# A change to a kernel

A Trainium2 kernel in Tile. Each change is traced through the code before it is run; then its result is given, and at the end why.

## The reference

~~~python
import math
import jax, jax.numpy as jnp
from jax import lax
import numpy as np
D_MODEL = 2048
BATCH = 1
SEQ = 256
DEPTH = 1
N_META = 16
N_HEADS = 8
N_KV_HEADS = 2
HEAD_DIM = 128
ATTN_WIDTH = N_HEADS * HEAD_DIM
KV_WIDTH = N_KV_HEADS * HEAD_DIM
N_IDX_HEADS = 16
IDX_DIM = 64
TOPK_MAX = 256
CONV_WIDTH = D_MODEL // 2
CONV_K = 3
D_FF = 5632
ROPE_THETA = 500000.0
ROT_DIV = 4
Q_BLOCK = 128
EPS = 1e-6
kernel_name = "hybrid_dsa_shortconv_macaron_block"
SPLITS = [ATTN_WIDTH, KV_WIDTH, KV_WIDTH, N_IDX_HEADS * IDX_DIM, IDX_DIM, N_IDX_HEADS,
          CONV_WIDTH, CONV_WIDTH, CONV_WIDTH, D_MODEL, D_MODEL]
IN_COLS = int(sum(SPLITS))
SPLIT_POINTS = [int(v) for v in np.cumsum(SPLITS)[:-1]]
def rms_norm(x, g):
    xf = x.astype(jnp.float32)
    y = xf * lax.rsqrt(jnp.mean(xf * xf, axis=-1, keepdims=True) + EPS)
    return (y * g.astype(jnp.float32)).astype(x.dtype)
def swiglu(x, w_gate, w_up, w_down):
    return (jax.nn.silu(x @ w_gate) * (x @ w_up)) @ w_down
def rope_tables(n_pos, rot_dim):
    inv = ROPE_THETA ** (-jnp.arange(0, rot_dim, 2, dtype=jnp.float32) / rot_dim)
    ang = jnp.arange(n_pos, dtype=jnp.float32)[:, None] * inv[None, :]
    return jnp.cos(ang), jnp.sin(ang)
def partial_rope(x, cos, sin):
    half = cos.shape[-1]
    rot = 2 * half
    x1 = x[..., :half].astype(jnp.float32)
    x2 = x[..., half:rot].astype(jnp.float32)
    c = cos[None, :, None, :]
    s = sin[None, :, None, :]
    r1 = (x1 * c - x2 * s).astype(x.dtype)
    r2 = (x2 * c + x1 * s).astype(x.dtype)
    return jnp.concatenate([r1, r2, x[..., rot:]], axis=-1)
def causal_depthwise_conv(x, w, b):
    y = lax.conv_general_dilated(
        x, w[:, None, :].astype(x.dtype), window_strides=(1,),
        padding=[(CONV_K - 1, 0)], dimension_numbers=('NWC', 'WIO', 'NWC'),
        feature_group_count=x.shape[-1])
    return y + b.astype(x.dtype)
def dsa_sparse_attention(q, k, v, q_idx, k_idx, w_idx, k_sel):
    B, T = q.shape[0], q.shape[1]
    n_blk = -(-T // Q_BLOCK)
    Tp = n_blk * Q_BLOCK
    pad = Tp - T
    rep = N_HEADS // N_KV_HEADS
    def to_blocks(a):
        a = jnp.pad(a, [(0, 0), (0, pad)] + [(0, 0)] * (a.ndim - 2))
        return jnp.moveaxis(a.reshape((B, n_blk, Q_BLOCK) + a.shape[2:]), 1, 0)
    qpos = jnp.arange(Tp, dtype=jnp.int32).reshape(n_blk, Q_BLOCK)
    kpos = jnp.arange(T, dtype=jnp.int32)
    def block(args):
        qb, qib, wb, pb = args
        causal = kpos[None, :] <= pb[:, None]
        dots = jnp.einsum('bqhd,bsd->bqhs', qib, k_idx)
        isc = jnp.einsum('bqhs,bqh->bqs', jax.nn.relu(dots), wb).astype(jnp.float32)
        isc = jnp.where(causal[None], isc, -jnp.inf)
        _, sel = lax.top_k(isc, k_sel)
        valid = sel <= pb[None, :, None]
        ks = jax.vmap(lambda a, i: a[i])(k, sel)
        vs = jax.vmap(lambda a, i: a[i])(v, sel)
        qg = qb.reshape(B, Q_BLOCK, N_KV_HEADS, rep, HEAD_DIM)
        s = jnp.einsum('bqgrd,bqkgd->bqgrk', qg, ks).astype(jnp.float32) * (HEAD_DIM ** -0.5)
        s = jnp.where(valid[:, :, None, None, :], s, -jnp.inf)
        p = jax.nn.softmax(s, axis=-1).astype(vs.dtype)
        o = jnp.einsum('bqgrk,bqkgd->bqgrd', p, vs)
        return o.reshape(B, Q_BLOCK, ATTN_WIDTH)
    out = lax.map(block, (to_blocks(q), to_blocks(q_idx), to_blocks(w_idx), qpos))
    out = jnp.moveaxis(out, 0, 1).reshape(B, Tp, ATTN_WIDTH)[:, :T]
    return out
def setup_inputs(seed: int = 0) -> dict:
    key = jax.random.key(seed)
    ks = jax.random.split(key, 20)
    f32 = jnp.float32
    def w(k, shape, fan_in):
        return jax.random.normal(k, shape, f32) * (fan_in ** -0.5)
    def gain(k, shape):
        return 1.0 + 0.02 * jax.random.normal(k, shape, f32)
    L = DEPTH
    return {
        "x": jax.random.normal(ks[0], (BATCH, SEQ, D_MODEL), f32),
        "meta_tokens": jax.random.normal(ks[1], (N_META, D_MODEL), f32),
        "ffn1_norm_g": gain(ks[2], (L, D_MODEL)),
        "ffn1_w_gate": w(ks[3], (L, D_MODEL, D_FF), D_MODEL),
        "ffn1_w_up": w(ks[4], (L, D_MODEL, D_FF), D_MODEL),
        "ffn1_w_down": w(ks[5], (L, D_FF, D_MODEL), D_FF),
        "mix_norm_g": gain(ks[6], (L, D_MODEL)),
        "w_in": w(ks[7], (L, D_MODEL, IN_COLS), D_MODEL),
        "q_norm_g": gain(ks[8], (L, HEAD_DIM)),
        "k_norm_g": gain(ks[9], (L, HEAD_DIM)),
        "conv_w": w(ks[10], (L, CONV_K, CONV_WIDTH), CONV_K),
        "conv_b": 0.01 * jax.random.normal(ks[11], (L, CONV_WIDTH), f32),
        "w_attn_branch": w(ks[12], (L, ATTN_WIDTH, D_MODEL), ATTN_WIDTH),
        "w_conv_branch": w(ks[13], (L, CONV_WIDTH, D_MODEL), CONV_WIDTH),
        "w_out": w(ks[14], (L, D_MODEL, D_MODEL), D_MODEL),
        "ffn2_norm_g": gain(ks[15], (L, D_MODEL)),
        "ffn2_w_gate": w(ks[16], (L, D_MODEL, D_FF), D_MODEL),
        "ffn2_w_up": w(ks[17], (L, D_MODEL, D_FF), D_MODEL),
        "ffn2_w_down": w(ks[18], (L, D_FF, D_MODEL), D_FF),
    }
def reference(x, meta_tokens, ffn1_norm_g, ffn1_w_gate, ffn1_w_up, ffn1_w_down,
              mix_norm_g, w_in, q_norm_g, k_norm_g, conv_w, conv_b,
              w_attn_branch, w_conv_branch, w_out,
              ffn2_norm_g, ffn2_w_gate, ffn2_w_up, ffn2_w_down):
    B, S, D = x.shape
    meta = jnp.broadcast_to(meta_tokens[None].astype(x.dtype), (B, N_META, D))
    h = jnp.concatenate([meta, x], axis=1)
    T = h.shape[1]
    k_sel = min(TOPK_MAX, S // 4)
    cos_a, sin_a = rope_tables(T, HEAD_DIM // ROT_DIV)
    cos_i, sin_i = rope_tables(T, IDX_DIM // ROT_DIV)
    for l in range(DEPTH):
        u = rms_norm(h, ffn1_norm_g[l])
        h = h + 0.5 * swiglu(u, ffn1_w_gate[l], ffn1_w_up[l], ffn1_w_down[l])
        u = rms_norm(h, mix_norm_g[l])
        z = u @ w_in[l]
        q, k, v, qi, ki, wi, xc, gate_b, gate_c, ga, gc = jnp.split(z, SPLIT_POINTS, axis=-1)
        q = partial_rope(rms_norm(q.reshape(B, T, N_HEADS, HEAD_DIM), q_norm_g[l]), cos_a, sin_a)
        k = partial_rope(rms_norm(k.reshape(B, T, N_KV_HEADS, HEAD_DIM), k_norm_g[l]), cos_a, sin_a)
        v = v.reshape(B, T, N_KV_HEADS, HEAD_DIM)
        qi = partial_rope(qi.reshape(B, T, N_IDX_HEADS, IDX_DIM), cos_i, sin_i)
        ki = partial_rope(ki.reshape(B, T, 1, IDX_DIM), cos_i, sin_i)[:, :, 0]
        y_attn = dsa_sparse_attention(q, k, v, qi, ki, wi, k_sel) @ w_attn_branch[l]
        y_conv = (gate_b * causal_depthwise_conv(gate_c * xc, conv_w[l], conv_b[l])) @ w_conv_branch[l]
        merged = jax.nn.sigmoid(ga) * y_attn + jax.nn.sigmoid(gc) * y_conv
        h = h + merged @ w_out[l]
        u = rms_norm(h, ffn2_norm_g[l])
        h = h + 0.5 * swiglu(u, ffn2_w_gate[l], ffn2_w_up[l], ffn2_w_down[l])
    return h[:, N_META:]
_drawn_inputs = setup_inputs
def setup_inputs(seed=0):
    import zlib
    import numpy as np
    out = dict(_drawn_inputs(seed))
    spreads = {}
    factors = {'ffn1_norm_g': 4.243,
     'q_norm_g': 84.061,
     'k_norm_g': 27.85,
     'conv_b': 48.138,
     'ffn2_norm_g': 7.819}
    for name, (base, spread) in spreads.items():
        noise = np.random.default_rng([zlib.crc32(name.encode()), seed]).standard_normal(out[name].shape)
        drawn = base * np.exp(spread * noise) if base else spread * noise
        out[name] = __import__('jax').numpy.asarray(drawn.astype(out[name].dtype))
    for name, factor in factors.items():
        out[name] = (out[name] * factor).astype(out[name].dtype)
    return out
~~~

## The kernel

This version passes the check below. Parts that the changes do not touch are left out, as marked.

~~~python
from contextlib import ExitStack
import numpy as np
import concourse.bass as bass
import concourse.tile as tile
from concourse import mybir
from concourse._compat import with_exitstack
F32 = mybir.dt.float32
F32R = mybir.dt.float32r
AF = mybir.ActivationFunctionType
ALU = mybir.AluOpType
AX = mybir.AxisListType
P = 128
D = 2048
KD = D // P
FF = 5632
NF = FF // P
FHALF = NF // 2
SEQ = 256
META = 16
T = META + SEQ
H = 8
G = 2
HD = 128
# ... lines 24 to 26 left out
KC = CW // P
# ... lines 28 to 35 left out
SEEN = [META, META + P, T]
NKW = DI + HI
SMALL = 3 * KD + 3 * KC + KC + 2 * HD
ROPE = 2 * 16 + 2 * 8
MM_BUFS = 4
RAW_BUFS = 3
SPLIT_BUFS = 4
AHEAD = 3
NT = SEQ // P
# ... lines 45 to 60 stand in the diff
SUB = 1024
RAW = 2048
class Stream:
    def __init__(self, nc, raw_pool, split_pool):
        self.nc = nc
        self.raw_pools, self.raw_bufs, self.n_raw = [raw_pool], RAW_BUFS, 0
        self.split_pools, self.ahead, self.n_tiles = [split_pool], AHEAD, 0
# ... lines 68 to 74 stand in the diff
    def add(self, src, n, width):
        per = min(SUB // width, SUB // P)
        g = len(self.loads)
        self.loads.append((src, n * width))
        for k in range(0, n, per):
            self.subs.append((g, "raw", k * width, min(per, n - k), width))
    def add_pair(self, src, kind):
        if kind == "C":
# ... lines 83 to 92 stand in the diff
        self.split_pools, self.ahead = [split_pool] + self.split_pools * 2, AHEAD + 2
        self.n_raw = self.n_tiles = 0
        self.sum_pool = sum_pool
    def load(self, upto):
        while self.n_loaded < min(upto, len(self.loads)):
            src, n = self.loads[self.n_loaded]
            pool = self.raw_pools[self.n_raw % len(self.raw_pools)]
            self.n_raw += 1
            raw = pool.tile([P, RAW], F32, name="raw")
# ... lines 102 to 155 stand in the diff
        self.waiting.append((max(self.at + lag - 1, least), fn))
    def early(self, fn, lag=1, least=0):
        self.first.append((max(self.at + lag - 1, least), fn))
    def run(self, queue, upto):
        due = sorted((w for w in queue if w[0] <= upto), key=lambda w: w[0])
        queue[:] = [w for w in queue if w[0] > upto]
        for _, fn in due:
            fn()
    def next(self):
        if not self.blocks:
            self.run(self.first, self.at)
            if self.steps:
                self.steps.pop(0)()
            self.split(self.at + 1 + self.ahead)
            self.run(self.waiting, self.at)
            self.blocks = self.ready.pop(self.at)
            self.at += 1
        return self.blocks.pop(0)
    def some(self, most):
        out = [self.next()]
        while self.blocks and len(out) < most:
            out.append(self.blocks.pop(0))
# ... lines 178 to 181 left out
    def flush(self):
        while self.first or self.waiting:
            at = min(w[0] for w in self.first + self.waiting)
            self.run(self.first, at)
            self.run(self.waiting, at)
# ... lines 187 to 208 left out
):
    nc = tc.nc
    const = ctx.enter_context(tc.tile_pool(name="const", bufs=1))
    raw_pool = ctx.enter_context(tc.tile_pool(name="rawp", bufs=RAW_BUFS))
    split_pool = ctx.enter_context(tc.tile_pool(name="splitp", bufs=SPLIT_BUFS))
    tmp = ctx.enter_context(tc.tile_pool(name="tmp", bufs=2))
    hold = ExitStack()
    hp = hold.enter_context(tc.tile_pool(name="hp", bufs=1, side="right"))
    before = ExitStack()
    psum = before.enter_context(tc.tile_pool(name="psum", bufs=MM_BUFS, space=bass.MemoryType.PSUM))
    ctx.enter_context(tc.manual_schedule())
    st = Stream(nc, raw_pool, split_pool)
    def chunks(src, i0, i1, width=P):
        for i in range(i0, i1):
            st.add(src[i], RAW // width, width)
    def ffn_chunks(wgu, wd, skip=0):
        for c in range(2):
            chunks(wgu, max(skip, c * 2 * FHALF), (c + 1) * 2 * FHALF)
            chunks(wd, c * FHALF, (c + 1) * FHALF)
    for a, b in ((0, 512), (512, 1024), (1024, RAW)):
        st.add(wgu1[0, :, a:b], (b - a) // P, P)
    ffn_chunks(wgu1, wd1, 1)
    chunks(wk, 0, G)
    st.add(wkw, KD, NKW)
    chunks(wv, 0, G)
    chunks(wqi, 0, 8, 512)
    chunks(wq, 0, 8, 512)
    chunks(wcv, 0, 3 * KC)
    chunks(wgc, 0, KD * 3 // 2)
    chunks(wga, 0, KD * 3 // 2)
# ... lines 239 to 245 stand in the diff
    h = hp.tile([P, KD, T], F32, name="h")
    flat = const.tile([P, KD * 2 * PITCH], F32R, name="act")
    act = flat.rearrange("p (k i t) -> p k i t", i=2, t=PITCH)
    ssq = [const.tile([P, T], F32, name=f"ssq{i}") for i in range(2)]
    R = const.tile([P, T], F32, name="R")
    rcol = const.tile([P, 6], F32, name="rcol")
    small = const.tile([P, SMALL], F32, name="small")
    rope = const.tile([P, 3, ROPE], F32, name="rope")
# ... lines 254 to 259 stand in the diff
    nc.scalar.dma_start(small, small_in)
    nc.scalar.activation(rcol, ones[:, :6], AF.Copy)
    def load_h(k0, k1):
        nc.sync.dma_start(h[:, k0:k1, :], h_in[:, k0:k1, :])
    load_h(0, 2)
# ... lines 265 to 281 left out
    def aux_tile(name="aux"):
        return psum.tile([P, 2, 512], F32, name=name, tag="aux", bufs=2)
    def mac(ps, whi, wlo, xhi, xlo, first, last):
        nc.tensor.matmul(ps, whi, xhi, start=first, stop=False)
        nc.tensor.matmul(ps, whi, xlo, start=False, stop=False)
        nc.tensor.matmul(ps, wlo, xhi, start=False, stop=last)
    def fmajor(ps, xhi, xlo, n):
        for k in range(n):
            whi, wlo = st.next()
            mac(ps, whi, wlo, xhi(k), xlo(k), k == 0, k == n - 1)
    def paired(ps, x, n, group=8):
        k = 0
        while k < n:
            blocks = st.some(min(group, n - k))
            for i, (whi, wlo) in enumerate(blocks, k):
                nc.tensor.matmul(ps.rearrange("p (a t) -> p a t", a=2), whi, x(i), start=i == 0, stop=False)
            for i, (whi, wlo) in enumerate(blocks, k):
                nc.tensor.matmul(ps[:, :SEQ], wlo, x(i)[:, 0, :], start=False, stop=i == n - 1)
            k += len(blocks)
    def joined(out, ps):
        u = tmp.tile([P, T], F32, name="u", tag="sq")[:, :SEQ]
        nc.scalar.activation(u, ps[:, SEQ:], AF.Copy)
        nc.vector.tensor_add(out, ps[:, :SEQ], u)
    def add_to(x, ps, scale, pairs):
        n = x.shape[1]
        nc.vector.scalar_tensor_tensor(x, ps[:, :n], scale, x, op0=ALU.mult, op1=ALU.add)
        if pairs:
            u = tmp.tile([P, T], F32, name="u", tag="sq")[:, :SEQ]
            nc.scalar.activation(u, ps[:, SEQ:], AF.Copy, scale=scale)
            nc.vector.tensor_add(x, x, u)
    def split_into(hi, lo, src):
        nc.scalar.activation(hi, src, AF.Copy)
        nc.vector.tensor_sub(lo, src, hi.bitcast(F32))
# ... lines 315 to 318 left out
    def next_act(d, gain, c0, at):
        x = h[:, d, c0:]
        g = gain[:, d : d + 1]
        hi, lo = (f(d, c0) for f in parts(at))
        nc.scalar.activation(hi, x, AF.Copy, scale=g)
        nc.vector.scalar_tensor_tensor(lo, x, g, hi.bitcast(F32), op0=ALU.mult, op1=ALU.subtract)
    def square(d, c0, act=True):
        x = h[:, d, c0:]
        to = ssq[d % 2][:, c0:]
# ... lines 328 to 349 left out
    def norm(c0, lag, ps, columns=False):
        box = {}
        def total():
            nc.vector.tensor_add(ssq[0][:, c0:], ssq[0][:, c0:], ssq[1][:, c0:])
# ... lines 354 to 372 left out
    def start_tiles(n, xhi, xlo):
        two = [aux_tile(f"start{i}") for i in range(2)]
        four = [two[i // 2][:, i % 2, :] for i in range(4)]
# ... lines 376 to 381 left out
    def ffn(c0, at, done, wait):
        n = T - c0
        a_hi, a_lo = parts(at)
        with tc.tile_pool(name=f"ffn{c0}", bufs=2, reuse_waits="tile") as fp:
            mid = fp.tile([P, FHALF, 2, PITCH], F32R, name="mid", bufs=1)
# ... lines 387 to 399 left out
            least = st.at + wait + 1
            for c in range(2):
                for f in range(FHALF):
                    box = {}
                    side = int(c == 0 and f < 2)
                    if side:
                        if f == 0:
                            four = start_tiles(n, xhi, xlo)
                        pg, pu = four[2 * f : 2 * f + 2]
# ... lines 409 to 416 left out
                    st.later(lambda f=f, box=box: split_into(i_hi[:, f, :], i_lo[:, f, :], box["v"]), 2 + side, least + 2)
                for d in range(KD):
                    pd = mm_tile("pd")
                    fmajor(pd[:, :n], lambda k: i_hi[:, k, :], lambda k: i_lo[:, k, :], FHALF)
                    st.later(lambda d=d, pd=pd: add_to(h[:, d, c0:], pd, 0.5, False))
                    if c == 1:
                        done(d)
    for d in range(KD):
# ... lines 425 to 435 left out
        elif d == 3:
# ... lines 437 to 439 left out
        elif d == 7:
            st.split(4)
    def done1(d):
        st.later(lambda: (next_act(d, gains[1], 0, LATER), square(d, 0)), 2)
    ffn(0, LATER, done1, 10)
    with ExitStack() as mix:
        a_hi, a_lo = parts(LATER)
        mp = mix.enter_context(tc.tile_pool(name="mix", bufs=1, reuse_waits="tile"))
        mw = mix.enter_context(tc.tile_pool(name="mixw", bufs=2, reuse_waits="tile"))
        R2 = mp.tile([P, T], F32, name="R2")
        wide2.append(R2)
        zz = [mp.tile([P, 1024], F32, name=f"zz{j}", tag=f"zz{j}") for j in range(2)]
        qiT = mp.tile([P, 8, SEQ], F32, name="qiT", tag="tA")
        qT = mp.tile([P, H, SEQ], F32, name="qT", tag="tB")
        ys = mp.tile([P, H, 2, SEQ], F32R, name="ys")
        cs = [mp.tile([P, KC // 2, 2, SEQ], F32R, name=f"cs{i}", tag=f"c{i}") for i in range(2)]
        vt = [mp.tile([P, G * HD], F32, name=f"vt{j}") for j in range(3)]
        kT = mp.tile([P, G, T], F32, name="kT")
        kiT = mp.tile([P, T], F32, name="kiT")
        acc = [mp.tile([P, T], F32, name=f"acc{j}") for j in range(2)]
        zk = [mp.tile([P, G * HD + NKW], F32, name=f"zk{j}") for j in range(3)]
        def tokens(ps_of, tts):
            k = 0
            while k < KD:
                blocks = [st.next()] + st.rest()
                for j in tts:
                    t0, n = TT[j]
                    for i, (whi, wlo) in enumerate(blocks):
# ... lines 468 to 475 left out
        def squares(ss, z, nh):
            for i in range(nh):
                junk = mw.tile([P, HD], F32, name="junk", bufs=1)[: z.shape[0]]
                nc.scalar.activation(junk, z[:, i, :], AF.Square, accum_out=ss[:, i : i + 1])
        def scaled(z, rr, nh, gain):
            for i in range(nh):
                nc.scalar.activation(z[:, i, :], z[:, i, :], AF.Copy, scale=rr[:, i : i + 1])
            nc.vector.tensor_mul(z, z, gain[:, None, :].to_broadcast([z.shape[0], nh, HD]))
        def rotate(z, j, rows, nh, half, at):
            cs = rope[:rows, j, at : at + half][:, None, :].to_broadcast([rows, nh, half])
            sn = rope[:rows, j, at + half : at + 2 * half][:, None, :].to_broadcast([rows, nh, half])
            x1, x2 = z[:, :, :half], z[:, :, half : 2 * half]
            t = mw.tile([P, 4, P], F32, name="rot", tag="rot", bufs=1)
            w = [t[:rows, i, : nh * half].rearrange("p (h d) -> p h d", d=half) for i in range(4)]
            nc.vector.tensor_mul(w[0], x1, cs)
            nc.vector.tensor_mul(w[1], x2, sn)
            nc.vector.tensor_mul(w[2], x2, cs)
            nc.vector.tensor_mul(w[3], x1, sn)
            nc.vector.tensor_sub(x1, w[0], w[1])
            nc.vector.tensor_add(x2, w[2], w[3])
        def take(dst, ps, j):
            n = TT[j][1]
            nc.scalar.activation(dst[:n], ps, AF.Copy, scale=rcol[:n, 2 * j : 2 * j + 1])
        norm(0, 2, aux_tile("norm"), True)
        zf = {}
        def soft_tile(name):
            return mw.tile([P, 4 * SEEN[1]], F32, name=name, tag="soft", bufs=3)
# ... lines 503 to 542 left out
        def k_turn(j):
# ... lines 544 to 550 left out
            def after():
                nc.scalar.activation(
                    kT[:, :, t0 : t0 + n],
                    px[:, 0, : 2 * P].rearrange("p (g t) -> p g t", t=P)[:, :, :n],
                    AF.Copy,
                )
                nc.scalar.activation(kiT[:, t0 : t0 + n], px[:, 0, 2 * P : 2 * P + n], AF.Copy)
# ... lines 558 to 608 left out
        def index_four(g):
# ... lines 610 to 612 left out
            def after():
                r = soft_tile("relu").rearrange("p (i t) -> p i t", i=4)
                nc.scalar.activation(r, px.rearrange("p a (b t) -> p (a b) t", t=SEQ)[:, :, : SEEN[1]], AF.Relu)
                for b in range(2):
                    for a in range(2):
                        weighed(1, 4 * g + 2 * b + a, r[:, 2 * a + b, :])
            st.later(after)
        def index_two(p):
            px = aux_tile("pidx")
            dots(px, 2, p, 0)
            def after():
                r = soft_tile("relu")[:, : 2 * T].rearrange("p (a t) -> p a t", a=2)
                nc.scalar.activation(r, px[:, :, :T], AF.Relu)
                for a in range(2):
                    weighed(2, 2 * p + a, r[:, a, :])
# ... lines 628 to 640 left out
        def scores(j, h0):
# ... lines 642 to 649 left out
            def after():
                s = soft_tile("soft")[:, : n * w].rearrange("p (i t) -> p i t", i=n)
                nc.vector.scalar_tensor_tensor(
                    s, ph[:, :, :w], SCALE, acc[j - 1][:, None, :w].to_broadcast([P, n, w]),
                    op0=ALU.mult, op1=ALU.add,
                )
                mx = mw.tile([P, 4], F32, name="mx")[:, :n]
                sm = mw.tile([P, 4], F32, name="sm")[:, :n]
                nc.vector.tensor_reduce(mx, s, axis=AX.X, op=ALU.max, negate=True)
                def power():
                    for i in range(n):
                        nc.scalar.activation(
                            s[:, i, :], s[:, i, :], AF.Exp, bias=mx[:, i : i + 1], accum_out=sm[:, i : i + 1]
                        )
                def share():
                    nc.vector.reciprocal(sm, sm)
                    nc.vector.tensor_mul(s, s, sm[:, :, None].to_broadcast([P, n, w]))
                pw[j, h0] = s
                st.later(power)
                st.early(share, 3)
            st.later(after)
        def p_turn(j, h0):
# ... lines 672 to 679 left out
            cols = slice((j - 1) * P, j * P)
            def after():
                for i in range(0, n, 2):
                    p = (h0 + i) // 2
                    if j == 1:
                        pT[p] = (
                            mp.tile([P, 2, 2, SEQ], F32, name=f"pTx{p}", tag=f"zz{p % 2}"),
                            mw.tile([META, 2, SEQ], F32, name="pTm"),
                        )
                    tx, tm = pT[p]
                    for b in range(j):
                        nc.scalar.activation(tx[:, :, b, cols], ph[:, i : i + 2, b * P : (b + 1) * P], AF.Copy)
                    nc.vector.tensor_copy(tm[:, :, cols], ph[:META, i : i + 2, j * P : (j + 1) * P])
            st.later(after)
        def values(p):
            px = aux_tile("ppv")
            tx, tm = pT.pop(p)
            for a in range(2):
                hh = 2 * p + a
                cols = slice((hh // (H // G)) * HD, (hh // (H // G) + 1) * HD)
# ... lines 700 to 710 left out
        def q_steps():
            left = len(steps)
# ... lines 713 to 759 left out
        def conv_b(c, pb, y):
# ... lines 761 to 763 left out
            to = cs[c // 4][:, c % 4]
            split_into(to[:, 0, :], to[:, 1, :], y)
        for c in range(KC):
# ... lines 767 to 772 left out
            st.later(lambda c=c, box=box: box.update(y=conv_first(c, box["x"])), 2)
# ... lines 774 to 776 left out
        while steps:
            steps.pop(0)()
            st.flush()
        m = [mp.tile([P, 8, SEQ], F32, name=f"m{i}", tag=t) for i, t in enumerate(("tA", "tB"))]
        ms = {}
        def gate(pgt):
            sg = mw.tile([P, SEQ], F32, name="sg", tag="cy")
# ... lines 784 to 786 left out
        def conv_merge(d, pcb, sg):
            to = m[d // 8][:, d % 8, :]
            joined(to, pcb)
            nc.vector.tensor_mul(to, to, sg)
        places = [("c0", 4), ("c1", 4), ("zz0", 2), ("zz1", 2), ("tA", 4)]
        def attn_merge(d, pab, sg):
            t = mw.tile([P, SEQ], F32, name="t", tag="cy")
# ... lines 794 to 796 left out
            if d not in ms:
                tag, n = places.pop(0)
                t = mp.tile([P, n, 2, SEQ], F32R, name=f"ms{d}", tag=tag)
                ms.update({d + i: t[:, i] for i in range(n)})
            split_into(ms[d][:, 0, :], ms[d][:, 1, :], sg)
        def conv_out(k):
            return cs[k // 4][:, k % 4]
        def attn_out(k):
            return ys[:, k]
        for branch, merge in ((conv_out, conv_merge), (attn_out, attn_merge)):
            for d in range(KD):
# ... lines 808 to 810 left out
                st.later(lambda pgt=pgt, box=box: box.update(s=gate(pgt)))
# ... lines 812 to 814 left out
        act2 = flat[:, : KD * 2 * SEQ].rearrange("p (k i t) -> p k i t", i=2, t=SEQ)
        made = {}
        def next_act2(d):
            x, g = h[:, d, META:], gains[2][:, d : d + 1]
            nc.scalar.activation(act2[:, d, 0, :], x, AF.Copy, scale=g)
# ... lines 820 to 835 stand in the diff
        for d in range(KD):
            po = mm_tile("po")
# ... lines 838 to 845 stand in the diff
    banks = ctx.enter_context(tc.tile_pool(name="banks", bufs=1, space=bass.MemoryType.PSUM, reuse_waits="tile"))
    raw2 = ctx.enter_context(tc.tile_pool(name="raw2", bufs=1, reuse_waits="tile"))
    split2 = ctx.enter_context(tc.tile_pool(name="split2", bufs=2, reuse_waits="tile"))
# ... lines 849 to 855 stand in the diff
        ps, n, total = box
        (xhi, xlo), (whi, wlo) = x, w
        nc.tensor.matmul(ps, xhi, whi, start=n == 0, stop=False)
        nc.tensor.matmul(ps, xhi, wlo, start=False, stop=False)
        nc.tensor.matmul(ps, xlo, whi, start=False, stop=n == total - 1)
        box[1] += 1
    def both(x):
        return x[:, 0, :], x[:, 1, :]
    def four_of(src, ka, kb):
        return [both(src[:, k, :, j * P : (j + 1) * P]) for k in (ka, kb) for j in range(NT)]
    def plain_half(b11, b12, b21, b22, c1, c2):
        w = st.next()
        mac3(c1, b21, w)
        mac3(c2, b22, w)
# ... lines 870 to 883 stand in the diff
                nc.tensor.transpose(ps[:, f * P : (f + 1) * P], m[j][:, f * P : (f + 1) * P], ident)
            def after(j=j, ps=ps):
# ... lines 886 to 892 stand in the diff
        for j in range(NT):
            t0 = META + j * P
            nc.tensor.matmul(ps[:, 2 * j : 2 * j + 2], ssq[0][:, t0 : t0 + P], ones[:, :2], start=True, stop=True)
        root, inverse = rsqrt(r2, ps[:, : 2 * NT], (P, 2 * NT), 1.0 / D)
        st.later(root)
        st.later(inverse, 2)
    def turn_h(q, j, tag):
        ps = bank(tag, "pht")
        for i in range(4):
# ... lines 902 to 1002 stand in the diff
            up_group(at)
        else:
            down_group(at, at[-1] == NG - 1)
        if at == 0:
            st.run(st.waiting, st.at + 2)
            hold.close()
            right.append(ctx.enter_context(tc.tile_pool(name="mid", bufs=1, side="right", reuse_waits="tile")))
    st.flush()
_INS = [
    "h", "small", "rope", "cbias", "ident", "wgu1", "wd1", "wk", "wkw", "wv", "wqi", "wq", "wcv", "wgc", "wga",
    "wo", "w2",
]
def _tiles(w, n):
    k, cols = w.shape[0] // P, w.shape[1] // n
    return np.ascontiguousarray(w.reshape(k, P, cols, n).transpose(2, 1, 0, 3)).reshape(cols, P, k * n)
# ... lines 1018 to 1026 left out
    return _chunks(np.concatenate([_tiles(w[: FF // 2], P), _tiles(w[FF // 2 :], P)]))
def _quads(w0, w1, i, j0, j1):
    rows = [w[2 * i * P : (2 * i + 2) * P, j * WIDE : (j + 1) * WIDE].reshape(2, P, WIDE) for w, j in ((w0, j0), (w1, j1))]
    return np.concatenate([rows[0][1], rows[0][0], rows[1][1], rows[1][0]], 1)
def _second(wg, wu, wd):
# ... lines 1032 to 1040 stand in the diff
def _columns(g):
    return np.ascontiguousarray(g.reshape(-1, P).T)
def _rope():
    tabs = []
    for rot in (HD // 4, DI // 4):
        e = -np.arange(0, rot, 2, dtype=np.float32) / np.float32(rot)
        inv = np.power(THETA, e.astype(np.float64)).astype(np.float32)
        ang = (np.arange(T, dtype=np.float32)[:, None] * inv[None, :]).astype(np.float64)
        tabs += [np.cos(ang).astype(np.float32), np.sin(ang).astype(np.float32)]
    tab = np.concatenate(tabs, 1)
    res = np.zeros((P, 3, ROPE), np.float32)
    for j, (t0, n) in enumerate(TT):
        res[:n, j] = tab[t0 : t0 + n]
    return res
def _cbias():
    t = META + np.arange(SEQ).reshape(2, P).T[:, :, None]
    return np.where(np.arange(T)[None, None, :] <= t, np.float32(0), np.float32(NEG)).astype(np.float32)
def _layout(x, meta_tokens, ffn1_norm_g, ffn1_w_gate, ffn1_w_up, ffn1_w_down, mix_norm_g, w_in, q_norm_g,
# ... lines 1059 to 1061 left out
    a = {"h": np.ascontiguousarray(hh.T.reshape(KD, P, T).transpose(1, 0, 2))}
# ... lines 1063 to 1081 left out
    at = np.concatenate([[0], np.cumsum(widths)])
    q, k, v, qi, ki, wi, xc, gb, gc_, ga, gcv = (w[:, at[i] : at[i + 1]] for i in range(11))
# ... lines 1084 to 1091 left out
def kernel(**inputs):
# ... lines 1093 to 1097 left out
    for name in _INS:
        x = np.ascontiguousarray(laid[name])
        arrays[f"in_{name}_dram"] = x
        args.append(nc.dram_tensor(f"in_{name}_dram", x.shape, mybir.dt.from_np(x.dtype), kind="ExternalInput").ap())
    args.append(nc.dram_tensor("out_0_dram", (SEQ, D), F32, kind="ExternalOutput").ap())
# ... lines 1103 to 1107 left out
~~~

## The check

Each version is built for the chip and then run in the instruction-level simulator with its race detector on. The run must end, and the outputs must be finite and agree with the reference within bounds. A version can fail by a data race, a semaphore race, a deadlock, NaN or inf, wrong values, a read of memory that it has not written, or a refusal by the build. The simulator fills memory that was never written with NaN and refuses most reads of bytes that still belong to an earlier tile. Tile gives a tile its slot at its first write; tiles of one tag take their slots in the order in which the code first writes them, while other ready work may be reordered; a deadlock over slots is found when the kernel is built.

## Change 1, to the kernel above

~~~diff
--- before.py
+++ after.py
@@ -45,16 +45,15 @@
 WIDE = 512
 NG = FF // WIDE
 PAIRS = KD // 2
-SEVEN = "SCSCSSCC"
-ORDER = [0, 1, 2, 3, 4, 6, 5, 7]
-FIRST_KINDS = "CCSCSSCC"
-FIRST_ORDER = [1, 3, 0, 5, 2, 4, 6, 7]
-PLAN = [
-    ("up", 0), ("up", 1), ("up", 2), ("down", (0, 1)), ("up", 3), ("up", 4), ("down", (2, 3)), ("up", 5),
-    ("up", 6), ("down", (4, 5)), ("up", 7), ("up", 8), ("down", (6, 7)), ("up", 9), ("up", 10), ("down", (8, 9, 10)),
-]
-def pairs_of(g):
-    return list(zip(FIRST_KINDS, FIRST_ORDER)) if g == 0 else list(zip(SEVEN, ORDER))
+KINDS = "SCCSCCCC"
+ORDER = [2, 0, 1, 4, 3, 5, 6, 7]
+PARTS = [range(0, 4), range(4, 8), range(8, NG)]
+PLAN = [step for gs in PARTS for step in [("up", g) for g in gs] + [("down", gs)]]
+def pairs_up(g):
+    return list(zip("CCSCSCCC", range(PAIRS)) if g == 0 else zip(KINDS, ORDER))
+def pairs_down(gs):
+    at = [(g, f) for g in gs for f in (0, 2)]
+    return [(k, g, f) for k, (g, f) in zip(KINDS if len(gs) > 3 else "SCCCCC", at)]
 LINE = 64
 PITCH = 5 * LINE
 LATER = LINE - META
@@ -68,7 +67,6 @@
         self.sum_pool = None
         self.loads, self.subs = [], []
         self.raw, self.ready, self.sums = {}, {}, {}
-        self.seven, self.n_sums = [], 0
         self.n_loaded = self.n_split = self.at = 0
         self.blocks, self.waiting, self.steps = [], [], []
         self.first = []
@@ -83,10 +81,9 @@
             self.add(src, 4, WIDE)
             return
         g = len(self.loads)
-        self.seven.append(g)
         self.loads.append((src, RAW))
         self.subs += [
-            (g, "sa", 0, 2, WIDE), (g, "sb", 0, 2, WIDE), (g, "raw", 0, 2, WIDE), (g, "raw", 2 * WIDE, 1, WIDE)
+            (g, "one", WIDE, 1, WIDE), (g, "sa", 0, 2, WIDE), (g, "sb", 0, 2, WIDE), (g, "two", 0, 2, WIDE)
         ]
     def widen(self, raw_pool, split_pool, sum_pool):
         self.raw_pools, self.raw_bufs = [raw_pool] + self.raw_pools * 3, RAW_BUFS + 1
@@ -102,54 +99,51 @@
             self.nc.sync.dma_start(raw[:, :n], src)
             self.raw[self.n_loaded] = raw
             self.n_loaded += 1
-        self.sum()
-    def sum(self):
-        nc = self.nc
-        while self.sum_pool and self.n_sums < len(self.seven):
-            g = self.seven[self.n_sums]
-            if g >= self.n_loaded or len(self.sums) > 1:
-                return
-            raw = self.raw[g]
-            a21 = raw[:, 3 * WIDE :].rearrange("p (q c) -> p q c", q=1).to_broadcast([P, 2, WIDE])
-            sa = self.sum_pool.tile([P, 2 * WIDE], F32, name="sa", bufs=2)
-            nc.gpsimd.tensor_add(
-                sa.rearrange("p (q c) -> p q c", q=2),
+    def total(self, g, kind):
+        raw = self.raw[g]
+        name = f"sum{kind}"
+        to = self.sum_pool.tile([P, 2 * WIDE], F32, name=name, tag=name)
+        self.sums[g, kind] = to
+        if kind == "sa":
+            self.nc.vector.tensor_add(
+                to.rearrange("p (q c) -> p q c", q=2),
                 raw[:, WIDE : 3 * WIDE].rearrange("p (q c) -> p q c", q=2),
-                a21,
+                raw[:, 3 * WIDE :].rearrange("p (q c) -> p q c", q=1).to_broadcast([P, 2, WIDE]),
             )
-            self.sums[g] = [sa, None]
-            self.n_sums += 1
-            if len(self.sums) == 1:
-                self.sum_rest(g)
-    def sum_rest(self, g):
-        nc, raw, sa = self.nc, self.raw[g], self.sums[g][0]
-        sb = self.sum_pool.tile([P, 2 * WIDE], F32, name="sb", bufs=1)
-        nc.gpsimd.tensor_add(sb[:, :WIDE], sa[:, WIDE:], raw[:, WIDE : 2 * WIDE])
-        nc.gpsimd.tensor_add(sb[:, WIDE:], sb[:, :WIDE], raw[:, :WIDE])
-        self.sums[g][1] = sb
+        else:
+            sa = self.sums.pop((g, "sa"))
+            self.nc.vector.tensor_add(to[:, :WIDE], sa[:, WIDE:], raw[:, WIDE : 2 * WIDE])
+            self.nc.vector.tensor_add(to[:, WIDE:], to[:, :WIDE], raw[:, :WIDE])
+        return to
     def split(self, upto):
         nc = self.nc
         while self.n_split < min(upto, len(self.subs)):
+            if self.subs[self.n_split][1] == "sa" and not self.sum_pool:
+                return
             g, kind, c, kk, width = self.subs[self.n_split]
             self.load(g + self.raw_bufs)
             n = kk * width
-            raw = self.raw[g] if kind == "raw" else self.sums[g][kind == "sb"]
-            raw = raw[:, c : c + n]
+            if kind in ("sa", "sb"):
+                raw = self.total(g, kind)
+            elif kind == "two":
+                raw = self.raw[g].rearrange("p (q c) -> p q c", c=WIDE)[:, 0:3:2, :]
+            else:
+                raw = self.raw[g][:, c : c + n]
             pool = self.split_pools[self.n_tiles % len(self.split_pools)]
             self.n_tiles += 1
             hi = pool.tile([P, SUB], F32R, name="whi")
             lo = pool.tile([P, SUB], F32R, name="wlo")
-            nc.scalar.activation(hi[:, :n], raw, AF.Copy)
-            nc.vector.tensor_sub(lo[:, :n], raw, hi[:, :n].bitcast(F32))
+            to = [x[:, :n] for x in (hi, lo)]
+            if kind == "two":
+                to = [x.rearrange("p (q c) -> p q c", q=2) for x in to]
+            nc.scalar.activation(to[0], raw, AF.Copy)
+            nc.vector.tensor_sub(to[1], raw, to[0].bitcast(F32))
             self.ready[self.n_split] = [
                 (hi[:, i * width : (i + 1) * width], lo[:, i * width : (i + 1) * width]) for i in range(kk)
             ]
             self.n_split += 1
             if kind == "sb":
-                del self.sums[g]
-                for x in self.sums:
-                    self.sum_rest(x)
-                self.sum()
+                del self.sums[g, kind]
             if self.n_split == len(self.subs) or self.subs[self.n_split][0] > g:
                 self.load(g + 1 + self.raw_bufs)
     def later(self, fn, lag=1, least=0):
@@ -239,7 +233,7 @@
     chunks(wo, 0, KD)
     i = 0
     for kind, at in PLAN:
-        for k, _ in pairs_of(at) if kind == "up" else [("C", 0)] * (len(at) * 4):
+        for k in [p[0] for p in (pairs_up(at) if kind == "up" else pairs_down(at) * 2)]:
             st.add_pair(w2[i], k)
             i += 1
     const.tile([P, 32], F32, name="lead")
@@ -254,6 +248,7 @@
     cbias = const.tile([P, 2, T], F32, name="cbias")
     ident = const.tile([P, P], F32, name="ident")
     ones = const.tile([P, P], F32, name="ones")
+    r2 = const.tile([P, 2 * NT], F32, name="r2")
     const.tile([P, 56], F32, name="fill")
     tmp.tile([P, 48], F32, name="fill", bufs=1)
     nc.gpsimd.memset(ones, 1.0)
@@ -820,16 +815,19 @@
             nc.vector.scalar_tensor_tensor(
                 act2[:, d, 1, :], x, g, act2[:, d, 0, :].bitcast(F32), op0=ALU.mult, op1=ALU.subtract
             )
+        def sums_into(t, x):
+            t = t.rearrange("p (f t) -> p f t", f=4)
+            nc.gpsimd.tensor_sub(t[:, 0, :], x[:, 0, :P], x[:, 0, P:])
+            nc.gpsimd.tensor_sub(t[:, 1, :], x[:, 0, P:], x[:, 1, P:])
+            nc.gpsimd.tensor_add(t[:, 2, :], x[:, 1, P:], t[:, 0, :])
+            nc.gpsimd.tensor_sub(t[:, 3, :], x[:, 1, :P], t[:, 2, :])
         def sums_of_tokens(i, to, room):
             x = room("x2").rearrange("p (j t) -> p j t", j=2)
             t = room("t4").rearrange("p (f t) -> p f t", f=4)
             for j in range(2):
                 d = 2 * i + j
                 nc.scalar.activation(x[:, j, :], h[:, d, META:], AF.Copy, scale=gains[2][:, d : d + 1])
-            nc.gpsimd.tensor_sub(t[:, 0, :], x[:, 0, :P], x[:, 0, P:])
-            nc.gpsimd.tensor_sub(t[:, 1, :], x[:, 0, P:], x[:, 1, P:])
-            nc.gpsimd.tensor_add(t[:, 2, :], x[:, 1, P:], t[:, 0, :])
-            nc.gpsimd.tensor_sub(t[:, 3, :], x[:, 1, :P], t[:, 2, :])
+            sums_into(t.rearrange("p f t -> p (f t)"), x)
             made[i] = to
             split_into(to[:, 0, :], to[:, 1, :], t.rearrange("p f t -> p (f t)"))
         spare = flat[:, KD * 2 * SEQ :].rearrange("p (s i t) -> p s i t", i=2, t=4 * P)
@@ -838,8 +836,8 @@
             paired(po, lambda k: ms[k], KD)
             st.later(lambda d=d, po=po: add_to(h[:, d, META:], po, 1.0, True))
             st.later(lambda d=d: (next_act2(d), square(d, META)), 2)
-            if d in (1, 5):
-                st.later(lambda d=d: sums_of_tokens(d // 2, spare[:, d // 4], lambda x: soft_tile(x)[:, :WIDE]), 3)
+            if d in (5, 9):
+                st.later(lambda d=d: sums_of_tokens(d // 2, spare[:, len(made)], lambda x: soft_tile(x)[:, :WIDE]), 3)
         st.flush()
     before.close()
     left = ctx.enter_context(tc.tile_pool(name="two", bufs=1, reuse_waits="tile"))
@@ -849,7 +847,6 @@
     st.widen(raw2, split2, left)
     ht = [left.tile([P, D], F32, name=f"ht{j}") for j in range(NT)]
     more = left.tile([P, 2, 2, 4 * P], F32R, name="more")
-    r2 = left.tile([P, 2 * NT], F32, name="r2")
     def bank(tag, name):
         return banks.tile([P, WIDE], F32, name=name, tag=tag)
     def mac3(box, x, w):
@@ -870,14 +867,20 @@
         w = st.next()
         mac3(c1, b11, w)
         mac3(c2, b12, w)
-    mids, waiting = {}, []
+    mids, waiting, made_mid = {}, [], {}
+    part = {g: gs for gs in PARTS for g in gs}
+    slot = {g: i for gs in PARTS for i, g in enumerate(gs)}
+    def small_tile(name):
+        return left.tile([P, WIDE], F32, name=f"v{name}", tag=f"v{name}")
     def turn_mid(tags):
         if not waiting:
             return
         g, m = waiting.pop(0)
-        pool = left if g % 3 == 2 else right[0]
-        to = pool.tile([P, 4, 2, SEQ], F32R, name="mid", tag=f"mid{g % 3}")
+        to = right[0].tile([P, 4, 2, SEQ], F32R, name="mid", tag=f"mid{slot[g]}")
         mids[g] = to
+        ks = [f // 2 for k, gg, f in pairs_down(part[g]) if gg == g and k == "S"]
+        if ks:
+            x = small_tile("x2").rearrange("p (i t) -> p i t", i=2)
         for j in range(NT):
             ps = bank(tags[j], "pt")
             for f in range(4):
@@ -886,7 +889,17 @@
                 cols = slice(j * P, (j + 1) * P)
                 src = ps.rearrange("p (f t) -> p f t", f=4)
                 split_into(to[:, :, 0, cols], to[:, :, 1, cols], src)
+                if ks:
+                    nc.scalar.activation(x[:, :, cols], src[:, 2 * ks[0] : 2 * ks[0] + 2, :], AF.Copy)
             st.later(after, 1 + j)
+        if ks:
+            def sums():
+                t = small_tile("t4")
+                sums_into(t, x)
+                two = more[:, len(made_mid) % 2]
+                split_into(two[:, 0, :], two[:, 1, :], t)
+                made_mid[g, 2 * ks[0]] = two
+            st.later(sums, 3)
     def norm2():
         nc.vector.tensor_add(ssq[0][:, META:], ssq[0][:, META:], ssq[1][:, META:])
         ps = bank("q1", "norm")
@@ -902,101 +915,91 @@
             t0 = META + j * P
             nc.tensor.transpose(ps[:, i * P : (i + 1) * P], h[:, 4 * q + i, t0 : t0 + P], ident)
         st.later(lambda: nc.scalar.activation(ht[j][:, q * WIDE : (q + 1) * WIDE], ps, AF.Copy))
-    def up_group(g):
-        todo = pairs_of(g)
-        kinds = [k for k, _ in todo]
+    def group(todo, hook, after_seven, after_end):
+        kinds = [k for k, _, _ in todo]
         ns, nc_ = kinds.count("S"), kinds.count("C")
         q = {}
-        def of(tag, total):
+        def of(tag):
             if tag not in q:
-                q[tag] = [bank(tag, tag), 0, total]
+                q[tag] = [bank(tag, tag), 0, {"q2": ns + 2 * nc_, "q3": ns + 2 * nc_, "q4": ns + 2 * nc_, "q8": 2 * nc_}.get(tag, ns)]
             return q[tag]
         buf = {}
-        def tile_of(name):
-            return left.tile([P, WIDE], F32, name=f"v{name}", tag=f"v{name}")
-        def copies(name, tag):
-            buf[name] = tile_of(name)
-            nc.scalar.activation(buf[name], q[tag][0], AF.Copy)
-        def after_seven():
-            copies("a", "q1")
-            buf["v"], buf["x"] = tile_of("v"), tile_of("x")
-            nc.vector.tensor_sub(buf["v"], q["q6"][0], buf["a"])
-            nc.vector.tensor_add(buf["x"], q["q7"][0], buf["v"])
-        def after_gate():
-            a, v = buf["a"], buf["v"]
-            nc.vector.tensor_add(a, q["q2"][0], a)
-            nc.scalar.activation(a, a, AF.Silu, scale=r2[:, 0:1])
-            nc.vector.tensor_sub(v, q["q3"][0], v)
-            nc.vector.tensor_add(v, v, buf["c"])
-            nc.scalar.activation(v, v, AF.Silu, scale=r2[:, 2:3])
-        def after_up():
-            e, x = tile_of("e"), buf["x"]
-            nc.vector.tensor_add(e, q["q4"][0], x)
-            nc.vector.tensor_add(x, q["q8"][0], x)
-            buf["e"] = e
-        def products():
-            x = buf["x"]
-            nc.vector.tensor_sub(x, x, buf["c"])
-            m = [left.tile([P, WIDE], F32, name=f"m{j}", tag=f"m{j}") for j in range(NT)]
-            for j, (u, s) in enumerate(((buf["e"], buf["a"]), (x, buf["v"]))):
-                nc.vector.scalar_tensor_tensor(m[j], u, r2[:, 2 * j : 2 * j + 1], s, op0=ALU.mult, op1=ALU.mult)
-            waiting.append((g, m))
-        tags = ["q1", "q5", "q6", "q7"]
-        for n, (kind, i) in enumerate(todo):
-            b11, b12, b21, b22 = four_of(act2, 2 * i, 2 * i + 1)
+        def recombine():
+            a, v, x, e = (small_tile(n) for n in "avxe")
+            buf.update(q2=a, q3=v, q4=x, q8=e)
+            nc.scalar.activation(a, q["q1"][0], AF.Copy)
+            nc.vector.tensor_sub(v, q["q6"][0], a)
+            nc.vector.tensor_add(x, q["q7"][0], v)
+            nc.vector.tensor_sub(v, q["q5"][0], v)
+            nc.vector.scalar_tensor_tensor(e, q["q5"][0], -1.0, x, op0=ALU.mult, op1=ALU.add)
+            after_seven(buf)
+        for n, (kind, four, ts) in enumerate(todo):
+            b11, b12, b21, b22 = four()
             if kind == "S":
-                t1, t3, t2, t4 = (both(made[i][:, :, f * P : (f + 1) * P]) for f in range(4))
-                mac3(of("q7", ns), t3, st.next())
-                mac3(of("q5", ns), t1, st.next())
-                mac3(of("q6", ns), t2, st.next())
-                mac3(of("q3", ns + 2 * nc_), b22, st.next())
-                mac3(of("q2", ns + 2 * nc_), b21, st.next())
-                mac3(of("q1", ns), b11, st.next())
-                mac3(of("q4", ns + 2 * nc_), t4, st.next())
+                t1, t3, t2, t4 = (both(ts()[:, :, f * P : (f + 1) * P]) for f in range(4))
+                mac3(of("q1"), b11, st.next())
+                for tag, t in (("q7", t3), ("q5", t1), ("q6", t2), ("q3", b22), ("q2", b21), ("q4", t4)):
+                    mac3(of(tag), t, st.next())
                 if "S" not in kinds[n + 1 :]:
-                    st.later(lambda: copies("c", "q5"))
-                    st.later(after_seven)
+                    st.early(recombine)
             else:
-                plain_half(b11, b12, b21, b22, of("q2", ns + 2 * nc_), of("q3", ns + 2 * nc_))
-                if n == len(todo) - 1:
-                    st.later(after_gate)
-                if n == len(todo) - 2:
-                    if g == 0:
-                        norm2()
-                    else:
-                        turn_mid(("q1", "q5"))
-                plain_half(b11, b12, b21, b22, of("q4", ns + 2 * nc_), of("q8", 2 * nc_))
-            if g == 0 and n < 2:
-                if n == 1:
-                    sums_of_tokens(4, more[:, 0], tile_of)
-                for k in range(2):
-                    for j in range(NT):
-                        turn_h(2 * n + k, j, tags[(2 * k + j) % 4])
-                if n == 1:
-                    st.later(lambda: sums_of_tokens(6, more[:, 1], tile_of), 2)
-        st.later(after_up)
-        st.later(products, 2)
+                plain_half(b11, b12, b21, b22, of("q2"), of("q3"))
+                hook(n)
+                plain_half(b11, b12, b21, b22, of("q4"), of("q8"))
+        st.early(lambda: after_end(q, buf))
+    def up_group(g):
+        def hook(n):
+            if g == 0:
+                if n == 5:
+                    norm2()
+                if n >= 5:
+                    for i in range(3 * n - 15, min(3 * n - 12, 8)):
+                        turn_h(i // 2, i % 2, ("q7", "q6", "q5")[i % 3])
+            elif n == 5:
+                turn_mid(("q1", "q5"))
+        def after_end(q, buf):
+            for tag in ("q3", "q2", "q4", "q8"):
+                nc.vector.tensor_add(buf[tag], q[tag][0], buf[tag])
+            for j, tag in enumerate(("q2", "q3")):
+                nc.scalar.activation(buf[tag], buf[tag], AF.Silu, scale=r2[:, 2 * j : 2 * j + 1])
+            def products():
+                m = [small_tile(f"m{j}") for j in range(NT)]
+                for j, (u, s) in enumerate((("q4", "q2"), ("q8", "q3"))):
+                    nc.vector.scalar_tensor_tensor(
+                        m[j], buf[u], r2[:, 2 * j : 2 * j + 1], buf[s], op0=ALU.mult, op1=ALU.mult
+                    )
+                waiting.append((g, m))
+            st.later(products, 2)
+        group(
+            [(k, lambda i=i: four_of(act2, 2 * i, 2 * i + 1), lambda i=i: made[i]) for k, i in pairs_up(g)],
+            hook, lambda buf: None, after_end,
+        )
+    PLACES = {"q2": (0, 0), "q3": (1, 0), "q4": (0, 1), "q8": (1, 1)}
     def down_group(gs, final):
-        for half, tags in enumerate((("q1", "q5", "q6", "q7"), ("q2", "q3", "q4", "q8"))):
-            total = len(gs) * 4
-            c11, c12, c21, c22 = ([bank(t, "pd"), 0, total] for t in tags)
-            at = 0
-            for g in gs:
-                for f in (0, 2):
-                    if half == 0 and at == 2:
-                        turn_mid(("q2", "q3"))
-                    b = four_of(mids[g], f, f + 1)
-                    plain_half(*b, c11, c12)
-                    plain_half(*b, c21, c22)
-                    at += 1
-            def after(half=half, cs=(c11, c12, c21, c22)):
-                for n, (ps, _, _) in enumerate(cs):
-                    j, c = n % 2, half * 2 * WIDE + n // 2 * WIDE
-                    to = ht[j][:, c : c + WIDE]
-                    nc.vector.scalar_tensor_tensor(to, ps, 0.5, to, op0=ALU.mult, op1=ALU.add)
+        pairs = pairs_down(gs)
+        for half in range(2):
+            def place(tag):
+                j, c = PLACES[tag]
+                c = half * 2 * WIDE + c * WIDE
+                return j, c, ht[j][:, c : c + WIDE]
+            def add_half(to, x):
+                nc.vector.scalar_tensor_tensor(to, x, 0.5, to, op0=ALU.mult, op1=ALU.add)
+            def after_seven(buf, place=place):
+                for tag in PLACES:
+                    add_half(place(tag)[2], buf[tag])
+            def after_end(q, buf, place=place):
+                for tag in ("q3", "q2", "q4", "q8"):
+                    j, c, to = place(tag)
+                    add_half(to, q[tag][0])
                     if final:
                         nc.sync.dma_start(out[j * P : (j + 1) * P, c : c + WIDE], to)
-            st.later(after)
+            group(
+                [
+                    (k, lambda g=g, f=f: four_of(mids[g], f, f + 1), lambda g=g, f=f: made_mid[g, f])
+                    for k, g, f in pairs
+                ],
+                lambda n: n == len(pairs) - 4 and half == 0 and turn_mid(("q1", "q5")), after_seven, after_end,
+            )
     right = []
     for kind, at in PLAN:
         if kind == "up":
@@ -1032,9 +1035,9 @@
     res = []
     for kind, at in PLAN:
         if kind == "up":
-            res += [_quads(wg, wu, i, at, at) for _, i in pairs_of(at)]
+            res += [_quads(wg, wu, i, at, at) for _, i in pairs_up(at)]
         else:
-            res += [_quads(wd, wd, 2 * g + f, 2 * m, 2 * m + 1) for m in range(2) for g in at for f in range(2)]
+            res += [_quads(wd, wd, 2 * g + f // 2, 2 * m, 2 * m + 1) for m in range(2) for _, g, f in pairs_down(at)]
     return np.stack(res)
 def _branch(gate, w):
     return _chunks(np.concatenate([_tiles(gate, P), _tiles(w, P)], 2))
~~~

### Trace

1. Hunks in order.
 - Constants: `KINDS`, `ORDER`, `PARTS`, `PLAN`, `pairs_up`, `pairs_down` replace the old plan. There are 11 up groups and three downs, over ranges 0-3, 4-7 and 8-10.
 - `Stream.__init__` and `add_pair`: an "S" load gets subs one, sa, sb, two.
 - `total` and `split`: weight sums move from GpSimd to Vector, with tags `sumsa` and `sumsb`, one slot each. A `return` guards "sa" before `widen`.
 - Stream list: `pairs_down(at) * 2` for downs.
 - `r2` moves from `left` to `const`.
 - `sums_into` is factored out; `sums_of_tokens` runs at d 5 and 9 into `spare[:, len(made)]`.
 - `turn_mid`: tags `mid0..mid3` all in `right[0]`, plus `vx2`, `vt4` and `more`.
 - `group`, `up_group`, `down_group`: banks q1..q8, tiles va, vv, vx, ve, `ht`, and the output DMAs.
 - `_second`: matching host order.

2. Stream order for S. With raw blocks r0=W21, r1=W11, r2=W22, r3=W12, the subs yield r1; sa=(W11+W12, W22+W12); sb=(W11+W12+W22, all four); then `[:, 0:3:2, :]` = r0, r2. Consumption is q1, q7, q5, q6, q3, q2, q4, seven blocks in that order. `total` is called after `self.load(g + self.raw_bufs)`, so raw exists.

3. Algebra. t = (b11-b12, b12-b22, b22+b11-b12, b21 minus the third).
 - q2+q1 = b11W11+b21W21.
 - v = q6-q1, x = q7+v = b11W12+(b22+b11-b12)W22.
 - q3+(q5-v) = b12W11+b22W21.
 - q4+x = b11W12+b21W22.
 - q8+(x-q5) = b12W12+b22W22.

 All four are right. Each Vector instruction in `recombine` has one PSUM tensor input, which the Trainium skill's PSUM page allows.

4. Totals. S gives one `mac3` to each of q2, q3, q4; C gives two each to q2, q3, q4, q8. `ns + 2 * nc_` and `2 * nc_` match the calls, so start and stop are placed correctly.

5. Token sums. Group 0 has S at pairs 2 and 4, later groups through `ORDER` also at 2 and 4. `made` gets 5//2=2 and 9//2=4. The tail of `flat` holds 32*(320-256)=2048 elements, i.e. two slots of 1024; `len(made)` gives 0, then 1. Correct.

6. Does group 0 reuse q1, q5..q7 too early? The last S is n=4, and `st.early(recombine)` runs at n=5's first fetch. `norm2` and `turn_h` come in `hook(5)`, after it. The i ranges are 0-2, 3-5, 6-7: all eight transposes are emitted before `hold.close()`. `after_end` runs in group 1 and reads no `h`. It reads `r2`, whose `inverse` was emitted during n=6. That closes.

7. Are mids ready? For down 0-3, S falls at (0,0) and (1,2). `turn_mid` for g=3 is at n=4 of half 0, and its copies run at the next two fetches, before n=6 reads `mids[3]`. In the last part it is at n=2, with the first read at n=4. `made_mid` slots are 0,1,0,1,0, each overwritten only after the previous down's matmuls. Correct.

8. Space. The visible left pool loses 4 KiB of sums, 8 KiB of mid2 and 2 KiB of vc. The right goes from 17408 B (`h`) to 32768 B. Net growth is about 1 KiB. Printed pools total: const about 49760, rawp 24576, splitp 32768, tmp 2368, raw2 8192, split2 16384, left 49152, right 32768 = 215968 B. The previous version by the same sum is about 214960 B, already above 212992 and yet built, so the limit set in the left-out setup is larger. The exact limit is not printed; no refusal can be derived.

9. a, v, x, e of one up group are last read in `products`, at the second fetch of the next group. The next `recombine` comes at least four fetches in, even for "SCCCCC". Weight-sum tiles: sa is last read by sb before the next S. No cycle appears.

10. `down_group` closures. `place` computes `c = half * 2 * WIDE + c * WIDE`. The default `place=place` pins the function object, but `half` inside `place` remains a free variable of `down_group`. Does each deferred call run while `half` still has its value?
 - `after_seven`, half 0: `st.early(recombine)` after n=3 (or n=0 in the last part) fires at the next C's first fetch, still in half 0. Right columns.
 - `after_end`, half 0: `st.early(lambda: after_end(q, buf))` is the last statement of `group`. Nothing runs the queue before the loop sets `half = 1`. It fires inside `self.run(self.first, self.at)` at half 1's first `st.next()`. `place("q2")` then gives c=1024, not 0; `place("q4")` gives 1536, not 512.
 - `after_end`, half 1: runs later with `half` = 1. Correct.

11. Consequence for values. In every down, half 0's q2, q3, q4, q8 products are added to `ht` columns 1024-2047, and columns 0-1023 receive only the `recombine` part. This happens on every schedule.

12. Consequence for the output. In the last down, `final` is true, since `range(8, 11)[-1]` is 10. The only store of `out` in view is `nc.sync.dma_start(out[j * P : (j + 1) * P, c : c + WIDE], to)`, using the same c. Half 0's four calls store columns 1024-2047, and half 1's calls, run by `st.flush()`, store 1024-2047 again. Columns 0-1023 of `out` are never written, and never-written memory holds NaN.

13. Do the doubled stores race? Half 1's `after_seven` writes the same `ht` slices between them, so it must wait for the first DMA's read, and the second DMA waits on the later Vector add. They are ordered through `ht`.

14. Host order. `2 * g + f // 2` with f in (0, 2) gives 2g and 2g+1, m outermost, agreeing with `pairs_down(at) * 2`; 88+44=132 chunks. Correct.

15. Weighing. The late-bound `half` is certain on every schedule. It makes half of the output unwritten and the other half wrong. The build and run should finish, and the finiteness test is met first: NaN in output columns 0-1023. If the output buffer held finite filler instead, the same fault would read as wrong values.

Verdict before the run: it produces NaN or inf (chance of passing: 3 in 100).

### Result

The version produced NaN or inf.

~~~text
output 0 (1, 256, 2048): relative error nan (under 2e-2 is asked for); farthest at (0, 0, 0): nan for -35.54530334472656; 262144 of 524288 elements are not finite
~~~

## Trying a fix

Step 10 found this fault: `place` reads `half` when the deferred `after_end` runs. Steps 11 and 12 fit the message: 262144 is 256 rows by 1024 columns, and the NaN at (0, 0, 0) lies in the columns that no store reaches. The repair has to pin `half` for each `place`.

~~~diff
--- before.py
+++ after.py
@@ -979,5 +979,5 @@
         pairs = pairs_down(gs)
         for half in range(2):
-            def place(tag):
+            def place(tag, half=half):
                 j, c = PLACES[tag]
                 c = half * 2 * WIDE + c * WIDE
~~~

The default fixes `half` when each `place` is made, so half 0's deferred `after_end` adds to and stores columns 0 to 1023, and half 1's the rest. No tile, instruction count or order changes. The other deferred functions close over arguments of their own call. The run already reached the comparison, so space and slots hold; the remaining risk is an error in the sums that the NaN hid. Chance of passing: 93 in 100.

The patched version passed the check.

The patched version passed, so the binding of `half` in `place` was the fault that failed the run, and the sums that the NaN had hidden agree with the reference within bounds. The patch cures it, adds no order and gives up nothing of the change. The forecast is too narrow: `def after(j=j, ps=ps)` in `turn_mid` pins loop variables through defaults, not arguments of its call. The patched version was not run on a chip.

## Why change 1 failed

The rule is Python's: a free variable of a closure is read at the call, and a default is evaluated at the `def`. `place=place` therefore fixes which function is called, not the `half` that it reads.

Before the change, the deferred function itself used `half`, and `def after(half=half, cs=(c11, c12, c21, c22))` pinned it.

The addresses are fixed when the program is built, so a chip would also leave half the output unwritten and add products to the wrong columns (not run).

The trace in hindsight. Step 10 decided the case by asking when each deferred call runs and which `half` it then sees; step 12 turned that into an unwritten half. Both hold. Step 8 inferred that the left-out setup sets a larger space limit; the runs show only that the build had room. The first run settles step 15's doubt over what the unwritten output holds: NaN. The doubled stores of step 13 drew no race report. The trace named no second fault, and the patched version showed none.

To carry over. When code of a deferred callback is moved into a helper defined inside a Python loop, check every free loop variable of the callback and of each helper it calls, not only the callback's own defaults, against the trip in which the queue really runs it.
